# A change to a kernel

A Trainium2 kernel in Tile. Each change is traced through the code before it is run; then its result is given, and at the end why.

## The inputs

From the reference program:

~~~python
D_MODEL = 1024
BATCH = 1
SEQ = 1024
DEPTH = 2
GRID_W = 64
CTX_LEN = 256
HEAD_DIM = 64
GROUP_W = D_MODEL // 4
N_HEADS = GROUP_W // HEAD_DIM
N_KV_HEADS = N_HEADS // 2
GQ = N_HEADS // N_KV_HEADS
KV_W = N_KV_HEADS * HEAD_DIM
IN_W = 5 * GROUP_W + 2 * (GROUP_W + 2 * KV_W)
SHORT_CONV = 3
CONF_CONV = 31
WINDOW = 128
Q_BLOCK = 128
N_EXPERTS = 16
EXPERT_FF = D_MODEL
CAPACITY_FACTOR = 2
ROPE_THETA = 10000.0
EPS = 1e-6
kernel_name = "hybrid_headgroup_ec_moe_diffusion_trunk"
_drawn_inputs = setup_inputs
def setup_inputs(seed: int = 0) -> dict:
    key = jax.random.key(seed)
    ks = jax.random.split(key, 24)
    f32 = jnp.float32
    nrm = lambda k, shape, scale: jax.random.normal(k, shape, f32) * scale
    d = D_MODEL
    return {
        "x": nrm(ks[0], (BATCH, SEQ, d), 1.0),
        "c": nrm(ks[1], (BATCH, d), 1.0),
        "ctx": nrm(ks[2], (BATCH, CTX_LEN, d), 1.0),
        "c_ctx": nrm(ks[3], (d,), 1.0),
        "ada_w": nrm(ks[4], (DEPTH, d, 6 * d), 0.5 * d ** -0.5),
        "ada_b": nrm(ks[5], (DEPTH, 6 * d), 0.01),
        "norm1_g": 1.0 + nrm(ks[6], (DEPTH, d), 0.01),
        "norm2_g": 1.0 + nrm(ks[7], (DEPTH, d), 0.01),
        "w_in": nrm(ks[8], (DEPTH, d, IN_W), d ** -0.5),
        "conv_a_w": nrm(ks[9], (DEPTH, SHORT_CONV, GROUP_W), SHORT_CONV ** -0.5),
        "conv_b_w": nrm(ks[10], (DEPTH, CONF_CONV, GROUP_W), CONF_CONV ** -0.5),
        "conv_b_b": nrm(ks[11], (DEPTH, GROUP_W), 0.01),
        "conv_ln_g": 1.0 + nrm(ks[12], (DEPTH, GROUP_W), 0.01),
        "conv_ln_b": nrm(ks[13], (DEPTH, GROUP_W), 0.01),
        "sink": nrm(ks[14], (DEPTH, N_HEADS), 1.0),
        "q_norm_g": 1.0 + nrm(ks[15], (DEPTH, HEAD_DIM), 0.01),
        "k_norm_g": 1.0 + nrm(ks[16], (DEPTH, HEAD_DIM), 0.01),
        "w_out": nrm(ks[17], (DEPTH, d, d), d ** -0.5),
        "router_w": nrm(ks[18], (DEPTH, d, N_EXPERTS), d ** -0.5),
        "w_gate": nrm(ks[19], (DEPTH, N_EXPERTS, d, EXPERT_FF), d ** -0.5),
        "w_up": nrm(ks[20], (DEPTH, N_EXPERTS, d, EXPERT_FF), d ** -0.5),
        "w_down": nrm(ks[21], (DEPTH, N_EXPERTS, EXPERT_FF, d), EXPERT_FF ** -0.5),
        "final_g": 1.0 + nrm(ks[22], (d,), 0.01),
    }
def setup_inputs(seed=0):
    import zlib
    import numpy as np
    out = dict(_drawn_inputs(seed))
    spreads = {}
    factors = {'ctx': 3.51,
     'ada_b': 3.838,
     'norm1_g': 8.0,
     'norm2_g': 57.296,
     'conv_b_b': 64.0,
     'conv_ln_g': 200.0,
     'conv_ln_b': 200.0,
     'sink': 8.0,
     'q_norm_g': 64.0,
     'k_norm_g': 64.0,
     'final_g': 181.562,
     'c_ctx': 2.777,
     'conv_b_w': 3.505}
    for name, (base, spread) in spreads.items():
        noise = np.random.default_rng([zlib.crc32(name.encode()), seed]).standard_normal(out[name].shape)
        drawn = base * np.exp(spread * noise) if base else spread * noise
        out[name] = __import__('jax').numpy.asarray(drawn.astype(out[name].dtype))
    for name, factor in factors.items():
        out[name] = (out[name] * factor).astype(out[name].dtype)
    return out
~~~

## The kernel

This version passes the check below. Parts that the changes do not touch are left out, as marked.

~~~python
import itertools
from contextlib import ExitStack, nullcontext
import concourse.bass as bass
import concourse.tile as tile
from concourse import mybir
from concourse.masks import make_identity
from concourse._compat import with_exitstack
F32 = mybir.dt.float32
F32R = mybir.dt.float32r
BF = mybir.dt.bfloat16
I32 = mybir.dt.int32
U32 = mybir.dt.uint32
# ... lines 13 to 17 left out
D = 1024
S = 1024
C = 256
NE = 16
EPS = 1e-6
PUMP_A = 1
ADA1 = 2
EV = (0, 2)
XPB = 8
PR = {"S": 0, "T": 50, "V": 0, "X": 100}
# ... lines 28 to 34 stand in the diff
RA = (6, 4)
RB = 2
YB = (1, 2)
MB = ((11, 5, 5), (14, 5, 4))
NEG = -1.0e30
CPRI = 400
GRP = {"ab": 0, "ac": 256, "ah": 512, "bv": 768, "bg": 1024, "cq": 1280, "ckv": 1536, "dq": 1792, "dkv": 2048}
def bcast(ap, n, off, width):
    return bass.AP(tensor=ap.tensor, offset=ap.offset + off, ap=[[0, n], [1, width]])
class Trunk:
    def __init__(self, tc, ctx, t, out, layers=2, experts=NE):
# ... lines 46 to 49 left out
        self.cp = ctx.enter_context(tc.tile_pool(name="cp", bufs=1))
        self.dp = ctx.enter_context(tc.tile_pool(name="dp", bufs=1, space=DRAM))
# ... lines 52 to 55 left out
        self.xs = [t["x"]] + [self.dp.tile([S, D], F32, name=f"xacc{i}") for i in range(2)]
        self.xcs = [t["ctx"], self.dp.tile([C, D], F32, name="xcacc")]
        self.h2 = [self.dp.tile([S, D], F32, name=f"h2_{i}") for i in range(2)]
        self.hc2 = self.dp.tile([C, D], F32, name="hc2")
        self.cd = {g: self.dp.tile([S, 512], F32, name="spill_" + g) for g in "cd"}
# ... lines 61 to 64 left out
        self.affc = self.cp.tile([NE, C], F32, name="affc")
        self.n1T = self.cp.tile([128, 2, 8], F32, name="n1T")
        self.small_consts()
    def small_consts(self):
# ... lines 69 to 77 left out
        nc.vector.tensor_scalar(self.seg, self.seg, float(NE), 512.0, op0=OP.is_ge, op1=OP.mult)
        tmp = self.tc.tile_pool(name="tmp", bufs=1)
# ... lines 80 to 97 left out
    def split(self, src, hi, lo):
        a = self.nc.scalar.activation(hi, src, AF.Copy)
        self.mark = self.nc.vector.tensor_sub(lo, src, hi.bitcast(F32))
        return a, self.mark
# ... lines 102 to 140 left out
    def ada_bias(self, l, g, sp):
        nc = self.nc
        bias = sp.tile([128, 4, 128], F32, name="abias", bufs=1)
# ... lines 144 to 158 left out
    def ada0(self, l, stage, sp, ps, pq):
        nc, t = self.nc, self.t
        bias = self.ada_bias(l, 0, sp)
        n1T = self.n1T[:, l]
        for hf in range(2):
# ... lines 164 to 182 left out
    def ada(self, l, g, stage, kn, sp, ps):
        nc = self.nc
        bias = self.ada_bias(l, g, sp)
# ... lines 186 to 197 left out
    def norm_a(self, src, n, xp, sp, fast=False):
        nc = self.nc
        ss = sp.tile([128, n], F32, name="ss")
        xt = []
        for c in range(n):
            x = xp.tile([128, D], F32, name="xt")
# ... lines 204 to 207 left out
        rs = self.rstd(sp, ss, n, D, nc.vector if fast else nc.gpsimd)
# ... lines 209 to 215 left out
        return xt
    def norm_b(self, l, r, xt, hh, hl, sp, pt):
        nc = self.nc
        n = len(xt)
        for k in range(8):
# ... lines 221 to 223 left out
            for c in range(n):
                nc.tensor.transpose(p[:, c * 128:c * 128 + 128], xt[c][:, k * 128:k * 128 + 128], self.idn)
            w = n * 128
            f = sp.tile([128, 512], F32, name="full")
            if k % 2:
                nc.scalar.activation(f[:, :w], p[:, :w], AF.Identity, scale=mT[:, r, 1, kq:kq + 1], bias=mT[:, r, 0, kq:kq + 1])
# ... lines 230 to 233 left out
            yield k
    def load_w(self, w, c0, wh, wl):
        nc = self.nc
        r = []
        for q in range(4):
            h = wh.tile([128, 2, 256], F32R, name="wh")
            raw = wl.tile([128, 2, 256], F32, name="wr", tag="w")
            nc.sync.dma_start(raw, w[256 * q:256 * q + 256, c0:c0 + 256].rearrange("(k p) f -> p k f", p=128))
            lo = wl.tile([128, 2, 256], F32R, name="wl", tag="w")
            self.split(raw, h, lo)
            r.append((h, lo))
        return r
    def mm3(self, p, lh, ll, rh, rl, first, last):
        nc = self.nc
        nc.tensor.matmul(p, lh, rh, start=first, stop=False)
        nc.tensor.matmul(p, lh, rl, start=False, stop=False)
        self.pe_mark = nc.tensor.matmul(p, ll, rh, start=False, stop=last)
    def mm_ch(self, p, W, cb, H, k):
        wh, wl = W[k // 2]
        cs = slice(cb * 128, cb * 128 + 128)
        self.mm3(p, wh[:, k % 2, cs], wl[:, k % 2, cs], H[0][:, k], H[1][:, k], k == 0, k == 7)
    def proj_tok(self, p, W, H, c):
        cs = slice(c * 128, c * 128 + 128)
        for k in range(8):
            wh, wl = W[k // 2]
            self.mm3(p, H[0][:, k, cs], H[1][:, k, cs], wh[:, k % 2], wl[:, k % 2], k == 0, k == 7)
    def layer_front(self, l):
        nc, tc, t = self.nc, self.tc, self.t
        need = l < self.layers - 1 or self.layers == 1
        if self.layers == 1:
            need = True
        self.need = need
        XO = 15
        CO = 15 + S + 15
        UL = CO + C + 15
        UC = S + 15 + C
        with ExitStack() as outer:
# ... lines 271 to 279 stand in the diff
                wh, wl, hp = pool(st, "wh", WHB), pool(st, "wl", WLB), pool(st, "hp", 1)
                mm, pt, ps = pool(st, "mm", 4, space=PSUM), pool(st, "pt", 2, space=PSUM), pool(st, "ps", 2, space=PSUM)
                rst, ph1 = ExitStack(), ExitStack()
# ... lines 283 to 289 stand in the diff
                ready = []
                def load():
                    c0 = next(loads, None)
                    if c0 is not None:
                        ready.append(self.load_w(w, c0, wh, wl))
                adst = (adr.tile([128, 2, 512], F32, name="raw") for _ in itertools.count())
                adg = itertools.chain(*(self.ada(l, g, adst, 2, adr, ps) for g in range(1 + l, 3)))
                par = self.layer_params(l, lp)
                if l == 0:
                    self.ada_in(sp, ps)
                    X = self.norm_a(self.xs[l][0:512], 4, xp, sp)
                    def stage():
                        for z in (u.rearrange("p b f -> p (b f)"), yT[:, 0:2].rearrange("p b f -> p (b f)")):
                            yield z[:, :2048].rearrange("p (k f) -> p k f", k=4)
                        for z in ("ch", "cl"):
                            yield hp.tile([128, 8, 256], F32R, name=z).bitcast(F32).rearrange("p a b -> p (a b)").rearrange(
                                "p (k f) -> p k f", k=4)
                        for z in ("hh1", "hl1"):
                            v = hp.tile([128, 8, 512], F32R, name=z).bitcast(F32)
                            yield v[:, 0:4]
                            yield v[:, 4:8]
                    a0 = self.ada0(0, stage(), adr, ps, pt)
                    self.pump(a0, 4)
                    load()
                    self.pump(a0, 4)
                else:
                    X = self.norm_a(self.xs[l][0:512], 4, xp, sp, True)
                    with tc.issue_after(self.ld_mark.ins), tc.issue_after(self.sc_marks[0].ins), tc.issue_after(self.sc_marks[1].ins):
                        load()
                        self.pump(adg, ADA1)
                if l:
                    with tc.issue_after(self.sc_marks[0].ins), tc.issue_after(self.sc_marks[1].ins):
                        self.param_T(l, par, sp, ps)
                else:
                    self.param_T(l, par, sp, ps)
                for a0, a1 in ((0, XO), (XO + S, CO), (CO + C, UL)):
                    nc.gpsimd.memset(u[:, :, a0:a1], 0.0)
                bg = pc = None
                def take(g, cb, p, n, yo, uo, po):
                    q = p[:, :n]
                    if g == "bg":
                        nc.scalar.activation(u[:, cb, uo:uo + n], q, AF.Sigmoid)
                    elif g == "bv":
                        nc.vector.tensor_mul(u[:, cb, uo:uo + n], u[:, cb, uo:uo + n], q)
                    elif g == "ac":
                        nc.scalar.activation(pc[:, cb, po:po + n], q, AF.Copy)
                    elif g == "ah":
                        nc.vector.tensor_mul(pc[:, cb, po:po + n], pc[:, cb, po:po + n], q)
                    else:
                        nc.scalar.activation(yT[:, cb, yo:yo + n], q, AF.Copy)
                def tick(i):
                    self.pump_b(bg, PUMP_I[i])
                    with tc.issue_after(self.pe_mark.ins):
                        self.pump(adg, 1)
                XS = [(512, 512 * i, XO + 512 * i, 1 + 512 * i) for i in range(2)]
                H = [None] * 3
                hh0 = tp.tile([128, 8, 512], F32R, name="hh0")
                toks = [(0, 0, XS[0]), (1, 1, (256, S + 15, CO, 3 + S)), (2, 0, XS[1])]
                W = ready.pop(0)
                load()
                for i, r, P in toks:
                    H[i] = [hh0 if z + str(i) == "hh0" else hp.tile([128, 8, P[0]], F32R, name=z + ("0", "", "1")[i])
                            for z in (("ch", "cl") if r else ("hh", "hl"))]
                    on = need or not r
# ... lines 354 to 359 left out
                    if i < 2:
                        with ExitStack() as q:
                            if l and not i:
                                q.enter_context(tc.issue_after(self.sc_marks[0].ins))
                                q.enter_context(tc.issue_after(self.sc_marks[1].ins))
                            X = self.norm_a(*((self.xs[l][512:1024], 4) if i else (self.xcs[l], 2)), xp, sp)
                    if on:
                        for cb in range(2):
                            take("bg", cb, pp[cb], *P)
                ph1.close()
                self.tables(l, par, pool(rst, "tab", 1, side="right"))
                cdp = pool(rst, "cdp", 4, side="right")
                sp = pool(rst, "spr", 2, side="right")
                for g in order[1:]:
                    W = ready.pop(0)
                    load()
# ... lines 376 to 382 stand in the diff
                            nc.gpsimd.memset(pc[:, :, a0:a1], 0.0)
                        KV = {z: self.prep_kv(z, cdc[z], kp, pt) for z in "dc"}
                    if g[0] in "ab":
                        for i, r, P in toks:
                            if r and not need:
                                continue
                            for cb in range(2):
# ... lines 390 to 394 left out
                            if g == "ab" and i == 0:
                                Q0 = {}
                                for n, z in enumerate("dc"):
                                    Q0[0, 0, z] = [[hh0[:, 4 * n + 2 * v + w] for w in range(2)] for v in range(2)]
                                    self.prep_q(0, 0, self.load_q(z, 0, 0, kp), Q0[0, 0, z], pt, "pt")
                        if g == "bv":
                            bg = self.conv_taps(par, u, yT, UC if need else S)
# ... lines 402 to 404 left out
                    for i, r, P in toks:
                        if r:
                            if need or not q:
# ... lines 408 to 410 left out
                                nc.scalar.activation(cdc[grp][:, :, o:o + 256], p, AF.Copy)
                                if grp == "d":
                                    self.norm_ctx(par, cdc["d"], q, sp)
                                tick(0)
                            continue
                        for c in range(0, 4, 2):
                            cd = cdp.tile([128, 2, 256], F32, name="cd")
# ... lines 418 to 420 left out
                            nc.scalar.activation(cd, p, AF.Copy)
                            ch = i * 2 + c
                            dst = self.cd[grp][ch * 128:ch * 128 + 256].rearrange("(c p) f -> p c f", p=128)
                            if not q:
                                nc.gpsimd.dma_start(dst[:, :, 384:], cd[:, :, 128:])
                            rt = self.rope(par, grp, q, cd, cdp, ch, sp)
                            nc.gpsimd.dma_start(dst[:, :, o:o + rt.shape[2]], rt)
# ... lines 428 to 440 stand in the diff
                with self.tc.high_priority(-LOWP):
                    self.pump(gen, n)
            else:
                with self.tc.issue_after(self.mark.ins):
                    self.pump(gen, n)
    def pump(self, gen, n):
        for _ in range(n):
            if next(gen, None) is None:
                return
    def layer_params(self, l, lp):
        nc, t = self.nc, self.t
        par = {}
        sink = lp.tile([128, 4], F32, name="sink")
        nc.sync.dma_start(sink, bcast(t["sink"], 128, l * 4, 4))
        par["sink"] = sink
        par["pT"] = lp.tile([128, 2, 37], F32, name="pT")
        return par
    def tables(self, l, par, tp):
        nc, t = self.nc, self.t
        for n in ("cos", "sin"):
            par[n] = tp.tile([128, 8, 64], F32, name=n)
            nc.sync.dma_start(par[n], t[n].rearrange("(c p) d -> p c d", p=128))
        for n, src in (("q", "q_norm_g"), ("k", "k_norm_g")):
            gtile = tp.tile([128, 64], F32, name="g" + n)
            nc.sync.dma_start(gtile, bcast(t[src], 128, l * 64, 64))
            par["g" + n] = gtile
            for tab in ("cos", "sin"):
                x = tp.tile([128, 8, 64], F32, name=tab + "_" + n)
                nc.vector.tensor_mul(x, par[tab], gtile[:, None, :].to_broadcast([128, 8, 64]))
                par[tab + "_" + n] = x
    def param_T(self, l, par, sp, ps):
# ... lines 472 to 481 left out
        nc.vector.tensor_copy(par["pT"], p[:, :128].rearrange("p (b f) -> p b f", b=2)[:, :, :37])
    def conv_a(self, par, pc, yT, need, pool):
        nc = self.nc
        pT = par["pT"]
        for b in range(2):
            for y0, p0, n in ((0, 0, 512), (512, 512, 512), (S + 15, S + 2, C)):
                if n == C and not need:
# ... lines 489 to 491 left out
                nc.scalar.activation(a, pc[:, b, p0:p0 + n], AF.Copy, scale=pT[:, b, 34:35])
                for k in (1, 2):
                    nc.vector.scalar_tensor_tensor(a, pc[:, b, p0 + k:p0 + k + n], pT[:, b, 34 + k:35 + k], a,
                                                   op0=OP.mult, op1=OP.add)
                nc.vector.tensor_mul(yT[:, b, y0:y0 + n], yT[:, b, y0:y0 + n], a)
    def conv_taps(self, par, u, yT, n):
        nc = self.nc
        pT = par["pT"]
        for k in range(31):
            for b in range(2):
                o, x = yT[:, 2 + b, :n], u[:, b, k:k + n]
                if k == 0:
                    nc.scalar.activation(o, x, AF.Identity, scale=pT[:, b, 0:1], bias=pT[:, b, 31:32])
                else:
                    nc.vector.scalar_tensor_tensor(o, x, pT[:, b, k:k + 1], o, op0=OP.mult, op1=OP.add)
                yield 1
    def conv_ln(self, par, u, yT, n):
        nc = self.nc
        pT = par["pT"]
        a = yT[:, 2:4]
        segs = [(0, 0, 512), (512, 512, 512)]
        if n > S:
            segs.append((S + 15, S, C))
        sp, ps = self.bgp
        ss = sp.tile([128, 10], F32, name="lnss")
        nch = 8 if n == S else 10
        for a0, y0, w in segs:
            p = ps.tile([128, 512], F32, name="pb")
            for b in range(2):
                nc.tensor.matmul(p[:, :w], self.mean, a[:, b, a0:a0 + w], start=b == 0, stop=b == 1)
            sq = u
            for b in range(2):
                nc.vector.tensor_sub(a[:, b, a0:a0 + w], a[:, b, a0:a0 + w], p[:, :w])
                nc.scalar.activation(sq[:, b, a0:a0 + w], a[:, b, a0:a0 + w], AF.Square)
                yield 1
            p = ps.tile([128, 512], F32, name="pb")
            for c in range(w // 128):
                for b in range(2):
                    nc.tensor.matmul(p[:, c:c + 1], sq[:, b, a0 + c * 128:a0 + c * 128 + 128], self.mean[:, 0:1],
                                     start=b == 0, stop=b == 1)
            nc.vector.tensor_copy(ss[:, y0 // 128:(y0 + w) // 128], p[:, :w // 128])
            yield 1
        rs = self.rstd(sp, ss[:, :nch], nch, 1.0)
        yield 1
        for a0, y0, w in segs:
            p = ps.tile([128, 512], F32, name="pb")
            for c in range(w // 128):
                ch = y0 // 128 + c
                nc.tensor.matmul(p[:, c * 128:c * 128 + 128], rs[:, ch:ch + 1].to_broadcast([128, 128]), self.idn,
                                 start=True, stop=True)
# ... lines 542 to 554 stand in the diff
        sq = sq[:, :n]
        nc.scalar.activation(sq, v, AF.Square)
        ss = sp.tile([128, n], F32, name="hss")
        nc.vector.tensor_reduce(ss, sq, axis=AX.X, op=OP.add)
        return self.rstd(sp, ss, n, 64, nc.gpsimd)
    def norm_ctx(self, par, cd, q, sp):
        nc = self.nc
        n = 4 if q else 2
        o = 0 if q else 256
        g = par["gq" if q else "gk"]
        for c in range(2):
            v = cd[:, c, o:o + n * 64].rearrange("p (h d) -> p h d", d=64)
            rs = self.head_rms(v, n, sp)
            nc.vector.tensor_mul(v, v, rs[:, :, None].to_broadcast([128, n, 64]))
            nc.vector.tensor_mul(v, v, g[:, None, :].to_broadcast([128, n, 64]))
    def rope(self, par, grp, q, cd, cdp, ch, sp):
# ... lines 571 to 575 left out
        rt = cdp.tile([128, 512], F32, name="rt", tag="cd")
        xc, xs, rt = (z[:, :2 * n] for z in (xc, xs, rt))
        sfx = ""
        vs = [cd[:, c, :n].rearrange("p (h d) -> p h d", d=64) for c in range(2)]
        if grp == "d":
# ... lines 581 to 583 left out
            nc.scalar.activation(sq.rearrange("p (c h) d -> p c (h d)", c=2), cd[:, :, :n], AF.Square)
# ... lines 585 to 587 left out
            rs = self.rstd(sp, ss, 2 * h, 64, nc.gpsimd)
            for c in range(2):
                nc.vector.tensor_mul(vs[c], vs[c], rs[:, c * h:c * h + h, None].to_broadcast([128, h, 64]))
        for c in range(2):
            for z, nm in ((xc, "cos"), (xs, "sin")):
                nc.vector.tensor_mul(z[:, c * n:c * n + n].rearrange("p (h d) -> p h d", d=64), vs[c],
                                     par[nm + sfx][:, ch + c, None, :].to_broadcast([128, h, 64]))
        o, xc, xs = (z.rearrange("p (g b d) -> p g b d", b=2, d=16) for z in (rt, xc, xs))
# ... lines 596 to 602 stand in the diff
            qp = E(tc.tile_pool(name="qp", bufs=4, reuse_waits="tile"))
            ld = E(tc.tile_pool(name="ld", bufs=2, reuse_waits="tile"))
            wk = E(tc.tile_pool(name="wk", bufs=2, reuse_waits="tile"))
            pS = E(tc.tile_pool(name="pS", bufs=2, space=PSUM, reuse_waits="tile"))
            pc = E(tc.tile_pool(name="pc", bufs=1, space=PSUM, reuse_waits="tile"))
            pb = E(tc.tile_pool(name="pb", bufs=3, space=PSUM, reuse_waits="tile"))
            self.bgp = (wk, pb)
            blocks = [(h, pr) for h in range(2) for pr in range(2)]
            groups = []
            for h, pr in blocks:
                big = [[(h, pr, qb, g) for g in "dc"] for qb in range(4 * h, 4 * h + 4)]
                if self.need and h == 0:
                    for i, qb in ((1, 8), (3, 9)):
                        big[i] = big[i] + [(2, pr, qb, g) for g in "dc"]
                groups.append([(j, u[k:k + 2]) for j, u in enumerate(big) for k in range(0, len(u), 2)])
            X = {}
# ... lines 619 to 621 left out
            def prep(h, pr, g):
                if h == 2:
                    q = [[qp.tile([128, 256], F32R, name=z + "c", bufs=4) for z in ("QH", "QL")] for _ in range(2)]
                elif pr:
                    q = [[qp.tile([128, 512], F32R, name=z) for z in ("QH", "QL")] for _ in range(2)]
                else:
                    o = 0 if g == "d" else 4
                    q = [[q0[:, o + 2 * v + w] for w in range(2)] for v in range(2)]
                self.prep_q(pr, h, X.pop((h, pr, g), cdc[g]), q, pb)
                Q[h, pr, g] = q
            def score(u, rs):
                h, pr, qb, g = u
                return Unit(self, (par, g, pr, qb, (Q[h, pr, g],) + KV[g], wk, pS, pc, pb), rs)
            def value(pair):
                d, c, rs = pair
                self.attn_value((d, c), rs, yT, wk, pb)
            with tc.manual_schedule(engines={nc.tensor.engine}):
                early()
                prev = None
# ... lines 641 to 647 stand in the diff
                            prev[0].tr(9)
                            prev[1].tr(1)
                        d.score(9)
                        d.expo()
                        if prev:
                            prev[1].tr(9)
                            value(prev)
                        self.pump_b(bg, PUMP_A)
                        c.score(1)
                        d.tr(1)
                        c.score(9)
# ... lines 659 to 664 stand in the diff
                            if self.need and h == 0 and b == 0:
                                for g in "dc":
                                    prep(2, pr, g)
                            if nxt and b == 1:
                                for g in "dc":
                                    load(*nxt, g)
                            if nxt and b >= 2:
                                prep(*nxt, "dc"[b - 2])
                prev[0].tr(9)
# ... lines 674 to 683 stand in the diff
        V = kp.tile([128, 10, 128], F32, name="V")
        for t0, n in ((8, 2), (0, 4), (4, 4)):
            if t0 < 8:
                src = self.cd[grp][t0 * 128:t0 * 128 + 512].rearrange("(c p) f -> p c f", p=128)
                x = kp.tile([128, 4, 128], F32, name="ldk")
                nc.gpsimd.dma_start(x, src[:, :, 256:384])
                nc.gpsimd.dma_start(V[:, t0:t0 + 4], src[:, :, 384:512])
            else:
                x = cdc[:, :, 256:384]
                nc.scalar.activation(V[:, t0:t0 + n], cdc[:, :, 384:512], AF.Copy)
# ... lines 694 to 698 left out
            for kv in range(2):
                a, b = 64 * kv, 64 * (1 - kv)
                hi = K[a:a + 64, kv, s0:s0 + w]
                nc.scalar.activation(hi, p[a:a + 64, :w], AF.Copy)
                nc.vector.tensor_sub(K[b:b + 64, kv, s0:s0 + w], p[a:a + 64, :w], hi.bitcast(F32))
        return K, V
    def load_q(self, grp, pr, half, ld):
        x = ld.tile([128, 4, 128], F32, name="ldq")
        self.nc.sync.dma_start(x, self.cd[grp][half * 512:half * 512 + 512, pr * 128:pr * 128 + 128].rearrange("(c p) f -> p c f", p=128))
        return x
    def prep_q(self, pr, half, x, Q, pb, name="pb"):
# ... lines 710 to 717 left out
        for hh in range(2):
            QH, QL = Q[hh]
            src = p[64 * hh:64 * hh + 64, :w]
            a, b = 64 * hh, 64 * (1 - hh)
            nc.scalar.activation(QH[a:a + 64, :w], src, AF.Copy, scale=0.125)
            nc.scalar.activation(QH[b:b + 64, :w], src, AF.Copy, scale=0.125)
# ... lines 724 to 726 left out
    def attn_score(self, par, grp, kv, qb, mats, wk, pS, pc, pb, rs):
        nc = self.nc
        Q, K, V = mats
        qs = slice(qb % 4 * 128, qb % 4 * 128 + 128)
        def score(o, hh, k0, n, more=False):
            for i, q in enumerate(Q[hh]):
# ... lines 733 to 738 left out
        Ps = [wk.tile([128, S + C if grp == "d" else 642], F32, name="P" + grp, bufs=3 if grp == "d" else 2) for _ in range(2)]
        if grp == "d":
# ... lines 741 to 755 left out
            for hh in range(2):
                m = nmc[:, hh:hh + 1]
                if nb:
# ... lines 759 to 762 left out
                    nc.scalar.activation(Ps[hh][:, C:], sx[hh], AF.Exp, bias=m, accum_out=sums[:, hh, 1:2])
                self.ex_mark = nc.scalar.activation(Ps[hh][:, :C], sc[:, hh], AF.Exp, bias=m, accum_out=sums[:, hh, 0:1])
        else:
            n = C + nb * 128
            ns = 2
            sx = [None, None]
            for hh in range(2):
                sx[hh] = pS.tile([128, S], F32, name="Sl", tag="Sx")
                score(sx[hh][:, :C], hh, S, C)
                for b0 in range(0, nb, 2):
                    w = min(2, nb - b0)
                    ms = [(b - b0, self.mlo if x0 + b < qb else self.mhi) for b in range(b0, b0 + w) if x0 + b != qb]
                    o = sx[hh][:, C + b0 * 128:C + (b0 + w) * 128]
# ... lines 776 to 778 left out
                yield None
            yield 1
            for hh in range(2):
                sk = slice(2 * kv + hh, 2 * kv + hh + 1)
                nc.vector.tensor_copy(sx[hh][:, n:n + 1], par["sink"][:, sk])
                self.mark = nc.vector.tensor_reduce(nm[hh], sx[hh][:, :n + 1], axis=AX.X, op=OP.max, negate=True)
                self.ex_mark = nc.scalar.activation(Ps[hh][:, :n + 1], sx[hh][:, :n + 1], AF.Exp, bias=nm[hh], accum_out=sums[:, hh, 0:1])
# ... lines 786 to 789 left out
        nc.gpsimd.tensor_copy(rs, sums[:, :, 0:1].to_broadcast([128, 2, 64]))
        yield Ps, kb
    def attn_tr(self, par, grp, kv, qb, mats, wk, pS, pc, pb, out, PT):
# ... lines 793 to 797 left out
        for g0 in range(0, 2 * nk, 4):
# ... lines 799 to 807 left out
            yield None
    def attn_value(self, units, rs, yT, wk, pb):
        nc = self.nc
        po = pb.tile([128, 2, 2, 128], F32, name="pb")
        for u in units:
            par, grp, kv, qb, (Q, K, V), *_ = u.a
            z, kb = int(grp == "d"), u.out[1]
            nk = len(kb)
            for i, b in enumerate(kb):
                for hh in range(2):
                    nc.tensor.matmul(po[64 * hh:64 * hh + 64, z, 0], V[:, b, kv * 64:kv * 64 + 64], u.PT[:, hh * nk + i],
# ... lines 819 to 825 stand in the diff
        rt = pool.tile([128, 2, 512], F32, name="wr", tag="w")
        h, q = i // 4, i % 4
        self.nc.sync.dma_start(rt, self.t["w_out"][l][256 * q:256 * q + 256, 512 * h:512 * h + 512].rearrange(
            "(k p) f -> p k f", p=128))
        return rt
    def load_cols(self, l, yp):
        nc, m = self.nc, self.mods[l]
        cols = yp.tile([40, 128], F32, name="cols")
        nc.gpsimd.memset(cols, 0.0)
        nc.sync.dma_start(cols[32:40], self.t["norm2_g"][l].rearrange("(k p) -> k p", p=128))
# ... lines 836 to 849 stand in the diff
            xp = E(tc.tile_pool(name="xp", bufs=5, reuse_waits="tile"))
# ... lines 851 to 868 stand in the diff
            streams = [(self.xs[l], self.xs[l + 1], self.h2[l], 8, 0)]
            if self.need:
                streams.append((self.xcs[0], self.xcs[1], self.hc2, 2, S))
            p = ps.tile([128, 512], F32, name="sm")
            nc.tensor.transpose(p[:, :40], cols, self.idn[:40, :40])
            cT = bp.tile([128, 5, 8], F32, name="cT")
            nc.vector.tensor_copy(cT, p[:, :40].rearrange("p (a k) -> p a k", k=8))
            bc, lg, Rs, shR = [], [], [], []
            for r in range(len(streams)):
                z = bp.tile([128, 8, 32], F32, name=f"Rs{r}")
                nc.vector.scalar_tensor_tensor(cT[:, 2 * r + 1], cT[:, 2 * r + 1], 1.0, cT[:, 4], op0=OP.add, op1=OP.mult)
                nc.vector.tensor_mul(z, R, cT[:, 2 * r + 1, :, None].to_broadcast([128, 8, 32]))
                Rs.append(z)
                p = ps.tile([128, 512], F32, name="sm")
                for k in range(8):
                    nc.tensor.matmul(p[:, :NE], cT[:, 2 * r, k:k + 1].to_broadcast([128, 128]), R[:, k, :NE],
# ... lines 885 to 887 left out
                shR.append(z)
# ... lines 889 to 893 left out
                bc.append(v)
                lg.append(bp.tile([128, 8, NE], F32, name=f"lg{r}"))
            def mmg(r, cs, res):
                src, dst, h2d, n, y0 = streams[r]
                ve = nc.gpsimd if r else nc.vector
                ss = wk.tile([128, 4], F32, name="ss", bufs=4)
                xt = []
                Y = []
                for c in cs:
                    yh = wk.tile([128, 8, 128], F32R, name="yh")
                    yl = wk.tile([128, 8, 128], F32R, name="yl")
                    for j, (yy, g) in enumerate(((yab, 15 if r else 0), (ycd, 0))):
# ... lines 906 to 914 stand in the diff
                    nc.sync.dma_start(x, src[c * 128:c * 128 + 128])
                    for hf in range(2):
# ... lines 917 to 923 stand in the diff
                        ve.tensor_tensor(x[:, sl], x[:, sl], tm, op=OP.add)
                        yield 1
                    nc.gpsimd.dma_start(dst[c * 128:c * 128 + 128], x)
                    jk = wk.tile([128, D], BF, name="junk", bufs=1)
                    nc.scalar.activation(jk, x, AF.Square, accum_out=ss[:, i:i + 1])
                    xt.append(x)
                res.extend([r, cs, ss, xt])
            def mm(r, cs):
                res = []
                self.pump(mmg(r, cs, res), 100)
                return res
            def norm(r, c, x, rs, h2d, off=False):
                ve = nc.gpsimd if r or off else nc.vector
                h = hp.tile([128, D], F32, name="h2t", tag="h2t")
                if r or off:
                    nc.scalar.activation(h, x, AF.Copy, scale=rs)
                    ve.tensor_tensor(h, h, bc[r]["sc2"], op=OP.mult)
                else:
                    ve.scalar_tensor_tensor(h, x, rs, bc[r]["sc2"], op0=OP.mult, op1=OP.mult)
                ve.tensor_tensor(h, h, bc[r]["sh2"], op=OP.add)
                nc.gpsimd.dma_start(h2d[c * 128:c * 128 + 128], h)
            def fin(r, cs, ss, xt, late=False):
                src, dst, h2d, n, y0 = streams[r]
                ve = nc.gpsimd if r else nc.vector
                rs = self.rstd(wk, ss[:, :len(cs)], len(cs), D, ve)
                for i, c in enumerate(cs):
                    hT = wk.tile([128, 8, 128], F32, name="h2T", bufs=1)
                    for b in range(2):
                        p = pt.tile([128, 4, 128], F32, name="pt")
                        for j in range(4):
                            nc.tensor.transpose(p[:, j], xt[i][:, (4 * b + j) * 128:(4 * b + j + 1) * 128], self.idn)
                        if late and b:
# ... lines 956 to 960 left out
                        for j in range(4):
                            nc.tensor.matmul(pl[32 * j:32 * j + 32, :128], Rs[r][:, 2 * j + k], hT[:, 2 * j + k],
                                             start=k == 0, stop=k == 1)
                    lt = wk.tile([128, 128], F32, name="lt")
                    nc.vector.tensor_copy(lt, pl[:, :128])
                    last = nc.tensor.matmul(pl[:, 128:128 + NE], lt, self.fold, start=True, stop=True)
                    nc.vector.scalar_tensor_tensor(lg[r][:, c if r else c % 4 * 2 + c // 4], pl[:, 128:128 + NE], rs[:, i:i + 1], shR[r], op0=OP.mult, op1=OP.add)
# ... lines 968 to 979 stand in the diff
            last, hn = fin(*prev, True)
            if self.need:
                c0 = []
                g = mmg(1, (0,), c0)
                with tc.issue_after(last.ins):
                    self.pump(g, CV)
            ex = self.smax(lg[0], wk)
            mk = self.aff_t(aff, lg[0], range(4), ps)
            with tc.issue_after(mk.ins), tc.issue_after(ex.ins):
                hn()
            self.topk_x(l, aff, wk, ps)
            if self.need:
                with tc.issue_after(self.tr_mark.ins):
                    self.pump(g, 9)
# ... lines 994 to 1062 left out
    def moe(self, l):
        nc, tc, t = self.nc, self.tc, self.t
        CTX = self.need
# ... lines 1066 to 1069 left out
        with ExitStack() as st:
            E = st.enter_context
            raw = _Ring([(E(tc.tile_pool(name=f"raw{i}", bufs=n, reuse_waits="tile")), n)
                         for i, n in enumerate((RA[l], MB[l][0] - RA[l]))])
            whp = E(tc.tile_pool(name="wh", bufs=MB[l][1], reuse_waits="tile"))
            wlp = E(tc.tile_pool(name="wl", bufs=MB[l][2], reuse_waits="tile"))
            wk = E(tc.tile_pool(name="wk", bufs=2, reuse_waits="tile"))
            wc = E(tc.tile_pool(name="wc", bufs=2, reuse_waits="tile"))
            mp = E(tc.tile_pool(name="mp", bufs=1, reuse_waits="tile"))
            psc = E(tc.tile_pool(name="psc", bufs=2, space=PSUM, reuse_waits="tile"))
            pst = E(tc.tile_pool(name="pst", bufs=2, space=PSUM, reuse_waits="tile"))
            psm = E(tc.tile_pool(name="psm", bufs=4, space=PSUM, reuse_waits="tile"))
# ... lines 1082 to 1121 left out
            def wsplit(x, q):
                if isinstance(x, list):
                    x, q = x[q // 2], 0
                wh = whp.tile([128, 2, 512], F32R, name="wh")
                wl = wlp.tile([128, 2, 512], F32R, name="wl")
                self.split(x[:, q:q + 2], wh, wl)
                return wh, wl
            def mm(rt, xh, xl, p):
                for h in range(2):
                    for kk in range(2):
                        x = rt[2 * h + kk]
                        for q in range(0, 4, 2):
                            wh, wl = wsplit(x, q)
                            for k in range(2):
                                K = kk * 4 + q + k
# ... lines 1137 to 1193 left out
            def silu(e, X):
                ext = {EXT[0]: [half(wk, "hh", 1), half(wk, "hl", 1)]} if e == 1 and not CTX else {}
                rt = loadw(t["w_gate"][l, e], 4 if e == 1 and CTX else 0, ext)
# ... lines 1197 to 1204 left out
            def up(e, X, h, hc):
                rt = hs if e == 0 and not CTX else loadw(t["w_up"][l, e], LATE if e == 0 and CTX else 0)
# ... lines 1207 to 1212 left out
                if CTX:
                    late = (rt, X[2], hc)
# ... lines 1215 to 1217 left out
            def down(e, h, hc, late, xg=None, rt=None):
# ... lines 1219 to 1221 left out
                rt, p = rt or loadw(t["w_down"][l, e], 0, ext), two()
# ... lines 1223 to 1230 left out
                if xg is not None:
                    nc.vector.tensor_add(ssg[0][:, 0:1], ssg[0][:, 0:1], ssg[0][:, 1:2])
                    rs = self.rstd(mp, ssg[0][:, 0:1], 1, D)
# ... lines 1234 to 1255 left out
            X = gather(0, x)
# ... lines 1257 to 1262 left out
            with tc.issue_after(self.tk_mark.ins):
                H = silu(0, X)
            for e in range(n):
                if e + 1 < n:
                    x = fetch(e + 1)
                late = up(e, X, *H)
# ... lines 1269 to 1288 left out
                if e + 1 < n:
                    X = gather(e + 1, x)
                    H2 = silu(e + 1, X)
                down(e, *H, late, xg, rd)
                if e + 1 < n:
                    H = H2
            self.pump(nxt, 100)
    def final(self, rows, fg, sp, jk):
        nc = self.nc
        for c, x in enumerate(rows):
# ... lines 1299 to 1301 left out
            rs = self.rstd(sp, ss, 2, D, nc.gpsimd if c % 2 else nc.vector)
# ... lines 1303 to 1331 left out
    def tile(self, *a, **k):
        return next(self.seq).tile(*a, **k)
# ... lines 1334 to 1336 left out
    def tile(self, shape, dt, name=None, bufs=None):
        return self.pool.tile(shape, dt, name={"sm": "pc"}.get(name, name))
# ... lines 1339 to 1357 left out
def kernel(**inputs):
# ... lines 1359 to 1372 left out
    for i, (shape, dtype) in enumerate(_OUTS):
        dt = _mybir.dt.from_np(_np.dtype(dtype))
        outs.append(nc.dram_tensor(f"out_{i}_dram", shape, dt, kind="ExternalOutput").ap())
# ... lines 1376 to 1381 left out
~~~

## The check

Each version is built for the chip and then run in the instruction-level simulator with its race detector on. The run must end, and the outputs must be finite and agree with the reference within bounds. A version can fail by a data race, a semaphore race, a deadlock, NaN or inf, wrong values, a read of memory that it has not written, or a refusal by the build. The simulator fills memory that was never written with NaN and refuses most reads of bytes that still belong to an earlier tile. Tile gives a tile its slot at its first write; tiles of one tag take their slots in the order in which the code first writes them, while other ready work may be reordered; a deadlock over slots is found when the kernel is built.

## Change 1, to the kernel above

~~~diff
--- before.py
+++ after.py
@@ -28,7 +28,6 @@
 LOWP = 0
 PUMP_I = (2, 1)
 WHB, WLB = 6, 8
-WOB = 6
 CV = 1
 LATE = 2
 EXT = (0, 2, 3)
@@ -271,9 +270,9 @@
             E = outer.enter_context
             lp = E(tc.tile_pool(name="lp", bufs=1))
             yT = lp.tile([128, 4, S + 15 + C], F32, name="yab")
-            tst = ExitStack()
+            tst, kst = ExitStack(), ExitStack()
             tp = tst.enter_context(tc.tile_pool(name="tp", bufs=1, side="right"))
-            cdc = {g: tp.tile([128, 2, 512], F32, name="cdc" + g) for g in "cd"}
+            cdc = {g: tp.tile([128, 2, 512], F32, name="cdc" + g, tag="cdc" + g) for g in "cd"}
             with ExitStack() as st:
                 def pool(stack, name, bufs, **kw):
                     return stack.enter_context(tc.tile_pool(name=name, bufs=bufs, reuse_waits="tile", **kw))
@@ -283,7 +282,7 @@
                 adr = pool(rst, "adr", 2, side="right")
                 sp = pool(ph1, "sp", 2, side="right")
                 xp = pool(ph1, "xp", XPB, side="right")
-                u = tp.tile([128, 2, UL], F32, name="u")
+                u = tp.tile([128, 2, UL], F32, name="u", tag="u")
                 w = t["w_in"][l]
                 order = ("bg", "bv", "dkv", "dq", "ckv", "cq", "ac", "ah", "ab")
                 loads = iter([GRP[g] for g in order])
@@ -376,7 +375,7 @@
                     if g == "ac":
                         self.pump(adg, 100)
                         rst.close()
-                        kp = pool(tst, "kp", 2, side="right")
+                        kp = pool(kst, "kp", 2, side="right")
                         pcp = pool(st, "pc", 1)
                         pc = pcp.tile([128, 2, S + C + 4], F32, name="pc")
                         for a0, a1 in ((0, 1), (1 + S, 3 + S), (3 + S + C, 4 + S + C)):
@@ -428,13 +427,27 @@
                             tick(0)
                 self.conv_a(par, pc, yT, need, pcp)
             yp = outer.enter_context(tc.tile_pool(name="yp", bufs=1, reuse_waits="tile"))
-            wr = outer.enter_context(tc.tile_pool(name="wr", bufs=4, reuse_waits="tile"))
+            wr = outer.enter_context(tc.tile_pool(name="wr", bufs=5, reuse_waits="tile"))
             ycd = yp.tile([128, 4, S + C], F32, name="ycd")
-            wo = []
-            act = self.attention(l, par, yT, ycd, cdc, KV, Q0, hh0, itertools.chain(bg, self.conv_ln(par, u, yT, UC if need else S)),
-                           lambda: wo.extend([self.load_cols(l, yp)] + [self.load_wo(l, wr, g) for g in range(4)]))
+            wo, wh, wl = [], [], []
+            def wsplit(i, pool=wr):
+                if i < 4:
+                    hi = hh0[:, 2 * i:2 * i + 2]
+                elif i < 6:
+                    hi = tp.tile([128, 2, 512], F32R, name="woh", tag="cdc" + "cd"[i - 4])
+                else:
+                    if i == 6:
+                        self.uw = tp.tile([128, 2, UL], F32R, name="woh", tag="u")
+                    hi = self.uw[:, i - 6, :1024].rearrange("p (k f) -> p k f", k=2)
+                wh.append(hi)
+                wl.append(pool.tile([128, 2, 512], F32R, name="wol", tag="w"))
+                self.split(wo[1 + i], wh[i], wl[i])
+            self.attention(l, par, yT, ycd, cdc, KV, Q0, hh0, itertools.chain(bg, self.conv_ln(par, u, yT, UC if need else S),
+                                                                                     self.conv_act(par, yT, UC if need else S)),
+                           lambda: wo.extend([self.load_cols(l, yp)] + [self.load_wo(l, wr, g) for g in range(4)]), wsplit)
+            kst.close()
+            self.out_proj(l, yT, ycd, wo, wr, wsplit, wh, wl)
             tst.close()
-            self.out_proj(l, yT, ycd, wo[1:], wr, act, wo[0])
     def pump_b(self, gen, n):
         if gen:
             if LOWP:
@@ -542,13 +555,14 @@
             for b in range(2):
                 nc.vector.tensor_mul(a[:, b, a0:a0 + w], a[:, b, a0:a0 + w], p[:, :w])
             yield 1
-    def conv_act(self, par, yT, need):
+    def conv_act(self, par, yT, n):
         pT = par["pT"]
-        for a0, w in [(0, 512), (512, 512)] + ([(S + 15, C)] if need else []):
+        yield 1
+        with self.tc.high_priority(500):
             for b in range(2):
-                v = yT[:, 2 + b, a0:a0 + w]
-                self.si_mark = self.nc.scalar.activation(v, v, AF.Silu, scale=pT[:, b, 32:33], bias=pT[:, b, 33:34])
-            yield 1
+                v = yT[:, 2 + b, :n]
+                self.nc.scalar.activation(v, v, AF.Silu, scale=pT[:, b, 32:33], bias=pT[:, b, 33:34])
+        yield 1
     def head_rms(self, v, n, sp):
         nc = self.nc
         sq = sp.tile([128, 6, 64], F32, name="hsq", bufs=1)
@@ -596,7 +610,7 @@
         for b in range(2):
             self.mark = nc.vector.tensor_add(o[:, :, b], xc[:, :, b], xs[:, :, 1 - b])
         return rt.rearrange("p (c f) -> p c f", c=2)
-    def attention(self, l, par, yab, yT, cdc, KV, Q, q0, bg, early):
+    def attention(self, l, par, yab, yT, cdc, KV, Q, q0, bg, early, wsplit):
         nc, tc = self.nc, self.tc
         with ExitStack() as st:
             E = st.enter_context
@@ -641,7 +655,7 @@
                 for i, units in enumerate(groups):
                     nxt = blocks[i + 1] if i + 1 < len(blocks) else None
                     for j, (b, (ud, uc)) in enumerate(units):
-                        rs = wk.tile([128, 2, 2, 64], F32, name="rsum", bufs=3)
+                        rs = wk.tile([128, 2, 2, 64], F32, name="rsum", bufs=2)
                         d, c = score(ud, rs[:, 1]), score(uc, rs[:, 0])
                         d.score(2)
                         if prev:
@@ -659,6 +673,8 @@
                         c.expo()
                         d.tr(2)
                         prev = (d, c, rs)
+                        if i == len(groups) - 1:
+                            wsplit(j)
                         self.pump_b(bg, PUMP_A)
                         h, pr = blocks[i]
                         if ud[0] < 2:
@@ -674,10 +690,6 @@
                 prev[1].tr(9, True)
                 value(prev)
             self.pump(bg, 1000)
-            act = self.conv_act(par, yab, self.need)
-            with tc.issue_after(self.ex_mark.ins):
-                self.pump(act, 1)
-        return act
     def prep_kv(self, grp, cdc, kp, pt):
         nc = self.nc
         K = kp.tile([128, 2, S + C], F32R, name="K")
@@ -819,7 +831,7 @@
                                      start=i == 0, stop=i == nk - 1)
         for z in range(2):
             nc.tensor.transpose(po[:, z, 1], rs[:, z].rearrange("p h d -> p (h d)"), self.idn)
-        rb = wk.tile([128, 2, 128], F32, name="rb")
+        rb = wk.tile([128, 2, 128], F32, name="rb", bufs=1)
         nc.scalar.activation(rb, po[:, :, 1], AF.Copy)
         self.mark = nc.vector.tensor_mul(yT[:, kv:kv + 3:2, qb * 128:qb * 128 + 128], po[:, :, 0], rb)
     def load_wo(self, l, pool, i):
@@ -836,14 +848,15 @@
         for r in range(2 if self.need else 1):
             nc.sync.dma_start(cols[16 * r:16 * r + 16], bass.AP(tensor=m.tensor, offset=m.offset + r * 6 * D + 3 * D,
                                                                 ap=[[128, 16], [1, 128]]))
-        return cols
-    def out_proj(self, l, yab, ycd, wo, wr, act, cols):
+        R = yp.tile([128, 8, 32], F32, name="R")
+        nc.gpsimd.memset(R, 0.0)
+        nc.sync.dma_start(R[:, :, :NE], self.t["router_w"][l].rearrange("(k p) e -> p k e", p=128))
+        return cols, R
+    def out_proj(self, l, yab, ycd, wo, wr, wsplit, wh, wl):
         nc, tc, t = self.nc, self.tc, self.t
         with ExitStack() as st:
             E = st.enter_context
-            whp = E(tc.tile_pool(name="woh", bufs=1, reuse_waits="tile"))
-            wp = E(tc.tile_pool(name="wp", bufs=WOB - 3, reuse_waits="tile"))
-            wlp = E(tc.tile_pool(name="wol", bufs=3, reuse_waits="tile"))
+            wp = E(tc.tile_pool(name="wp", bufs=4, reuse_waits="tile"))
             bp = E(tc.tile_pool(name="bp", bufs=1, reuse_waits="tile"))
             wk = E(tc.tile_pool(name="wk", bufs=2, reuse_waits="tile"))
             hp = E(tc.tile_pool(name="hp", bufs=2, reuse_waits="tile"))
@@ -851,18 +864,9 @@
             po = E(tc.tile_pool(name="po", bufs=4, space=PSUM, reuse_waits="tile"))
             pt = E(tc.tile_pool(name="pt", bufs=2, space=PSUM, reuse_waits="tile"))
             ps = E(tc.tile_pool(name="ps", bufs=2, space=PSUM, reuse_waits="tile"))
-            wh = whp.tile([128, 8, 2, 512], F32R, name="woh")
-            wl = []
-            def w_split(i0, i1):
-                for i in range(i0, i1):
-                    if i + 4 < 8:
-                        wo.append(self.load_wo(l, wp, i + 4))
-                    wl.append((wlp if i < 3 else wp if i < 4 else wr).tile([128, 2, 512], F32R, name="wol", tag="w"))
-                    self.split(wo[i], wh[:, i], wl[i])
-            w_split(0, 4)
-            R = xp.tile([128, 8, 32], F32, name="R", tag="xt")
-            nc.vector.memset(R, 0.0)
-            nc.sync.dma_start(R[:, :, :NE], t["router_w"][l].rearrange("(k p) e -> p k e", p=128))
+            cols, R = wo[0]
+            wo += [self.load_wo(l, wr if i == 4 else wp, i) for i in range(4, 8)]
+            late = [4, 5, 6, 7]
             n2 = hp.tile([128, D], F32, name="n2", tag="h2t")
             nc.sync.dma_start(n2, bcast(t["norm2_g"], 128, l * D, D))
             m = self.mods[l]
@@ -906,9 +910,9 @@
                         q = y0 + g + c * 128
                         mk = self.split(yy[:, :, q:q + 128], yh[:, 4 * j:4 * j + 4], yl[:, 4 * j:4 * j + 4])
                     Y.append((yh, yl))
-                if len(wl) < 8:
-                    with tc.issue_after(mk[0].ins), tc.issue_after(mk[1].ins):
-                        w_split(4, 8)
+                with tc.issue_after(mk[0].ins), tc.issue_after(mk[1].ins):
+                    while late:
+                        wsplit(late.pop(0), wp)
                 for i, c in enumerate(cs):
                     yh, yl = Y[i]
                     x = xp.tile([128, D], F32, name="xt", tag="xt")
@@ -917,7 +921,7 @@
                         p = po.tile([128, 512], F32, name="po")
                         sl = slice(hf * 512, hf * 512 + 512)
                         for k in range(8):
-                            self.mm3(p, yh[:, k], yl[:, k], wh[:, 4 * hf + k // 2, k % 2], wl[4 * hf + k // 2][:, k % 2],
+                            self.mm3(p, yh[:, k], yl[:, k], wh[4 * hf + k // 2][:, k % 2], wl[4 * hf + k // 2].bitcast(F32R)[:, k % 2],
                                      k == 0, k == 7)
                         tm = wk.tile([128, 512], F32, name="tm")
                         nc.vector.tensor_mul(tm, p, bc[r]["g1"][:, sl])
@@ -968,12 +972,10 @@
                     if not late:
                         norm(r, c, xt[i], rs[:, i:i + 1], h2d)
                 return last, lambda: norm(r, cs[0], xt[0], rs[:, 0:1], h2d, True)
-            prev, act_mark = None, self.si_mark
+            prev = None
             aff = wk.tile([2 * NE, 512], F32, name="aff", bufs=1)
             for cs in ((0, 1), (2, 3), (4, 5), (6,), (7,)):
                 cur = mm(0, cs)
-                with tc.issue_after(act_mark.ins):
-                    self.pump(act, 1)
                 if prev:
                     fin(*prev)
                 prev = cur
~~~

### Trace

**Step 1. The diff, hunk by hunk.**
- `WOB` goes.
- `cdc` and `u` get explicit tags in `tp` (bufs=1). A new stack `kst` takes `kp`.
- `wr` goes from 4 to 5 slots. A new closure `wsplit(i, pool=wr)` puts high halves into `hh0`, tags `cdcc`/`cdcd` and tag `u`, and low halves into `pool`, tag `w`. `conv_act` joins the background chain. `tst.close()` moves after `out_proj`.
- `conv_act` becomes two whole-width Silu activations under a priority.
- `rsum` goes 3 to 2 slots and `rb` to 1. `wsplit(j)` runs in the last attention group. The old Silu pump goes.
- `load_cols` also makes `R` in `yp`.
- `out_proj` drops `whp` and `wlp`, sets `wp` to 4 slots, loads w_out chunks 4 to 7 at once and splits them from `mmg` with `wsplit(late.pop(0), wp)`.
- `mm3` operands become `wh[4 * hf + k // 2]` and `wl[...].bitcast(F32R)`. The act pump in the loop goes.

**Step 2. Which `wsplit` calls run in attention?** `blocks` has four entries. The last group has `i == 3`, block (1, 1). With h = 1 nothing is added to `big`, so the four lists of two units give j = 0, 1, 2, 3. `wsplit` runs for 0 to 3, and `wo` then holds `[(cols, R), wr0, wr1, wr2, wr3]`, filled by `early()`. `wo[1 + i]` picks chunk i. Indices agree.

**Step 3. Is `hh0` still read as Q when `wsplit(0)` overwrites it?** Blocks with pr = 0 use `q0`, the last being (1, 0), group 2. At group 3, j = 0, the scores in hand use `qp` tiles, from `elif pr:`. The scores of group 2 were issued earlier, and the rest of the previous pair reads P, PT, V and `rs`, not Q. Tile orders the write after those reads. Closed by the `elif pr:` line.

**Step 4. Slots of `wr`, tag `w`, 5 slots.** First writes run wr0, wr1, wr2, wr3, wol0, wol1, wol2, wol3, then wr4 in `out_proj`.
- wol0 takes slot 5.
- `split(0)` is the last reader of wr0, so wol1 takes that slot.
- wol2 takes wr1's and wol3 takes wr2's.
- After `split(3)`, wr3 is free and wr4 loads there.

Full but moving: each low half after wol0 finds a slot freed by the split before it.

**Step 5. Slots of `wp`, tag `w`, 4 slots.** `load_wo` makes `pool.tile([128, 2, 512], F32, name="wr", tag="w")`. `wo += [self.load_wo(l, wr if i == 4 else wp, i) for i in range(4, 8)]` puts wr4 in `wr` and wr5, wr6, wr7 in `wp`: three slots taken. Then `while late: wsplit(late.pop(0), wp)` makes low halves by `pool.tile([128, 2, 512], F32R, name="wol", tag="w")`, with the same pool and tag.
- `wsplit(4, wp)`: wol4 takes the fourth slot. It reads wr4, whose release frees a slot in `wr`, not in `wp`.
- `wsplit(5, wp)`: wol5 needs a fifth slot. The four hold wr5, wr6, wr7, wol4.

**Step 6. Can any of those four be released before wol5 is written?**
- wr5 is read by `nc.scalar.activation(hi, src, AF.Copy)` and by `nc.vector.tensor_sub(lo, src, hi.bitcast(F32))`. The second is wol5's first write. A release depends on all accessors, so wr5 is held until the instruction that needs its slot has run.
- wr6 and wr7 are read by the subtractions that write wol6 and wol7, which come later in the same tag and also need `wp` slots.
- wol4 is read by the matmuls of `hf = 1`, k = 0 and 1, in every row chunk up to the last, c = 7 (and context rows when needed).

**Step 7. Could wol4 be freed first by letting the matmuls go on?** The last reader of wol4 is in the last row chunk. Chunk 0, `hf = 1`, reads `wl[4 + k // 2]`, so k = 2 already needs wol5. In code order the matmuls reach wol4's later readers only past that point; `mm3` accumulates into one PSUM tile with start at k = 0 and stop at k = 7, and `po` has 4 banks. Even with reordering, at most a few groups could open before `po` is exhausted, so wol4's readers for all eight row chunks cannot finish without wol5. The cycle is closed.

**Step 8. The old code put wr4 to wr7 and wl[3] in a `wp` of 3 slots and passed; does that excuse this count?** There wl[4] to wl[7] went into `wr`, where wr0 to wr2 were freed by splits 0 to 2, whose low halves sat in `wlp`. Splits 4 and 5 could therefore run ahead of split 3, release wr4 and wr5, and let wr7 and wl[3] in. The new code has no second pool for wol5 to wol7, so that escape is gone. Reordering cannot help.

**Step 9. Remaining places, briefly.**
- `uw` (tag `u`): shape `[128, 2, 1325]`, the view `[:, i - 6, :1024]` gives 2 x 512. It follows `conv_ln`'s last use of `u` as `sq`. Fine.
- Tags `cdcc`/`cdcd`: the old `cdc` readers are in attention or earlier, before `out_proj`. Fine.
- `conv_act` runs last in the chain, and `self.pump(bg, 1000)` drains it before `out_proj` reads `yab`. Tile orders the rest.
- `R` is memset on GpSimd and then loaded by DMA in `yp`; `cols, R = wo[0]` unpacks the pair.
- Space in `out_proj`: `whp` 32 KiB and `wlp` 12 KiB leave, while `tp` stays, with `cdc` 8, `hh0` 16 and `u` about 10.4 KiB, and `wp` and `wr` gain 4 KiB each. About level; the full total cannot be formed from the printed lines.
- `bitcast(F32R)` on an F32R tile changes nothing.

**Step 10. Weighing.** The one fault found is certain on every schedule: seven tiles of tag `w` pass through four slots of `wp`, and the fifth needs the slot of the tile it is computed from. A deadlock over slots is found when the kernel is built, so the forecast is that the build stops on the wait of wol5 in layer 0's `out_proj`, before any values are produced.

Verdict before the run: it deadlocks (chance of passing: 4 in 100).

### Result

The version deadlocked.

~~~text
DeadlockException: Deadlock detected!
Tile xt_7252 (needed by I-7253, InstDMACopy from kernel.py::919) is waiting for a slot of tag 'xt' (without tag= or offset=, a tile's tag is its name) of pool 'xp' (bufs=5); all of that tag's slots are held by xt_6840, xt_6901, xt_6975, xt_7036, xt_7191.
Tile wol_6830 (needed by I-6832, InstTensorTensor from kernel.py::99) is waiting for a slot of tag 'w' of pool 'wp' (bufs=4); all of that tag's slots are held by wol_6826, wr_6755, wr_6757, wr_6759.
Tile yh_6963 (needed by I-6965, InstActivation from kernel.py::98) is waiting for a slot of tag 'yh' (without tag= or offset=, a tile's tag is its name) of pool 'wk' (bufs=2); all of that tag's slots are held by yh_6813, yh_6819.
If the tiles on a line above must be live at the same time, raise bufs= for their tag or give some of them another tag.
  line 1380, in kernel: with _tile.TileContext(nc, schedule_with_timeline_sim=True) as tc:
~~~

## Trying a fix

Steps 5 and 6 found this fault. The message's `wol_6830` is wol5, and its holders in `wp` (bufs=4) are wol4 (`wol_6826`) and wr5, wr6, wr7 (`wr_6755`, `wr_6757`, `wr_6759`). Its `xt` and `yh` lines wait behind it; wol5 needs the slot of `wr` that split 4 frees.

~~~diff
--- before.py
+++ after.py
@@ -867,5 +867,5 @@
             cols, R = wo[0]
             wo += [self.load_wo(l, wr if i == 4 else wp, i) for i in range(4, 8)]
-            late = [4, 5, 6, 7]
+            late = [(4, wp), (5, wr), (6, wp), (7, wp)]
             n2 = hp.tile([128, D], F32, name="n2", tag="h2t")
             nc.sync.dma_start(n2, bcast(t["norm2_g"], 128, l * D, D))
@@ -913,5 +913,5 @@
                 with tc.issue_after(mk[0].ins), tc.issue_after(mk[1].ins):
                     while late:
-                        wsplit(late.pop(0), wp)
+                        wsplit(*late.pop(0))
                 for i, c in enumerate(cs):
                     yh, yl = Y[i]
~~~

In `wr`, wol0 to wol3 and wr4 fill five slots; split 4 frees wr4's for wol5. Split 5 then frees wr5's slot in `wp` for wol6, and split 6 frees wr6's for wol7. Every wait is on an earlier split, and no pool grows. The risk is a second fault that the deadlock hid: the late reuse of `u` and `cdc`, the two `rsum` slots or the moved Silu. Recounting them shows none. Chance of passing: 85 in 100.

The patched version passed the check.

The run confirms that the deadlock is gone and that no second fault shows in the check; the patched version was not run on a chip. The patch cures the fault and gives up no part of the change; the low halves of chunks 5, 6 and 7 each wait for the split before theirs. "wol5 needs the slot of `wr` that split 4 frees" is too strong: by the count, a fifth slot in `wp`, 4 KiB more, would also serve.

## Why change 1 failed

The rule that decides the case, from the message, is that a tile waits until a slot of its tag in its pool is released. A slot freed in another pool does not help it. Before the change, `wl[4]` to `wl[7]` were first written in `wr`, where splits 0 to 2, whose low halves sat in `wlp`, freed slots for the first three of them. So `wp` could drain.

On a chip. The build stops while the instructions are being ordered, so no program exists and nothing reaches a chip.

The trace in hindsight. The forecast was right, and steps 5 and 6 decided it.

At least one step has false words. Step 10: "the fifth needs the slot of the tile it is computed from". Any of the four slots would serve; step 6 rightly shows that none of the four can be released.

Step 8 holds for the original kernel. Its words "The new code has no second pool for wol5 to wol7" are true only of how the tiles were placed: the pool `wr` was there, and split 4 frees a slot in it, which the patched version uses.

The result settles the order question in step 7: no reordering found a way out. The trace named no second fault, and the patched version keeps the pool sizes and the `uw` views that step 9 weighed. Step 10's layer 0 is likely but not shown, as the message names no layer.

To carry over. When tiles and the results computed from them share one pool tag, list that tag's tiles in first-write order against its slots, and check that each waiting tile has a holder all of whose uses can finish before the waiting tile is written, also counting uses that wait for a later slot of the same tag.
